# Rescheduling of the modulation matmuls, the sample input projection and the first expert gathers in a two-layer trunk step

A Trainium2 kernel in raw Bass, reviewed for correctness before it was run.

## The reference

~~~python
import math
import jax, jax.numpy as jnp
from jax import lax
import numpy as np
D_MODEL = 1024
BATCH = 1
SEQ = 128
DEPTH = 2
DEC_BATCH = 1
DEC_SEQ = 256
PAST_LEN = 128
GRID_W = 64
Q_BLOCK = 128
ROPE_BASE = 10000.0
NORM_EPS = 1e-6
DIFF_HEADS = 4
DIFF_QK_DIM = 32
DIFF_V_DIM = 2 * DIFF_QK_DIM
MLA_HEADS = 4
MLA_Q_RANK = 256
MLA_KV_RANK = 128
MLA_NOPE_DIM = 64
MLA_ROPE_DIM = 32
MLA_V_DIM = 64
GQA_HEADS = 8
GQA_KV_HEADS = 2
GQA_HEAD_DIM = 64
GQA_GROUP = GQA_HEADS // GQA_KV_HEADS
MIX_WIDTH = DIFF_HEADS * DIFF_V_DIM + MLA_HEADS * MLA_V_DIM + GQA_HEADS * GQA_HEAD_DIM
IN_SIZES = (DIFF_HEADS * 2 * DIFF_QK_DIM, DIFF_HEADS * 2 * DIFF_QK_DIM, DIFF_HEADS * DIFF_V_DIM,
            MLA_Q_RANK, MLA_KV_RANK, MLA_ROPE_DIM,
            GQA_HEADS * GQA_HEAD_DIM, GQA_KV_HEADS * GQA_HEAD_DIM, GQA_KV_HEADS * GQA_HEAD_DIM)
IN_WIDTH = (3 * DIFF_HEADS * 2 * DIFF_QK_DIM - DIFF_HEADS * 2 * DIFF_QK_DIM + DIFF_HEADS * DIFF_V_DIM
            + MLA_Q_RANK + MLA_KV_RANK + MLA_ROPE_DIM
            + GQA_HEADS * GQA_HEAD_DIM + 2 * GQA_KV_HEADS * GQA_HEAD_DIM)
PEER_HEADS = 8
PEER_N_KEYS = 128
PEER_N_EXPERTS = PEER_N_KEYS * PEER_N_KEYS
PEER_KEY_DIM = 256
PEER_TOPK = 16
PEER_BLOCK = 128
kernel_name = "hybrid_diffusion_peer_trunk_step"
def layer_norm(x, g=None, b=None):
    xf = x.astype(jnp.float32)
    mu = xf.mean(-1, keepdims=True)
    var = jnp.square(xf - mu).mean(-1, keepdims=True)
    y = (xf - mu) * lax.rsqrt(var + NORM_EPS)
    if g is not None:
        y = y * g.astype(jnp.float32) + b.astype(jnp.float32)
    return y.astype(x.dtype)
def rms_norm(x, g):
    xf = x.astype(jnp.float32)
    y = xf * lax.rsqrt(jnp.mean(xf * xf, -1, keepdims=True) + NORM_EPS) * g.astype(jnp.float32)
    return y.astype(x.dtype)
def axial_rope(rows, rot_dim):
    t = jnp.arange(rows * GRID_W)
    row = (t // GRID_W).astype(jnp.float32)
    col = (t % GRID_W).astype(jnp.float32)
    n_freq = rot_dim // 4
    inv = ROPE_BASE ** (-jnp.arange(n_freq, dtype=jnp.float32) / n_freq)
    ang = jnp.concatenate([row[:, None] * inv, col[:, None] * inv], axis=-1)
    return jnp.cos(ang), jnp.sin(ang)
def apply_rope(x, cs):
    cos, sin = cs
    half = x.shape[-1] // 2
    shape = (1, cos.shape[0]) + (1,) * (x.ndim - 3) + (half,)
    c = cos.reshape(shape)
    s = sin.reshape(shape)
    x1, x2 = x[..., :half], x[..., half:]
    return jnp.concatenate([x1 * c - x2 * s, x1 * s + x2 * c], axis=-1).astype(x.dtype)
def sweep_queries(fn, *qs):
    B, S = qs[0].shape[:2]
    nb = S // Q_BLOCK
    blocks = tuple(jnp.moveaxis(q.reshape((B, nb, Q_BLOCK) + q.shape[2:]), 1, 0) for q in qs)
    out = lax.map(lambda blk: fn(*blk), blocks)
    out = jnp.moveaxis(out, 0, 1)
    return out.reshape((B, S) + out.shape[3:])
def mixers(h, rope, ctx, lp, lambda_init):
    B, S, _ = h.shape
    proj = h @ lp['w_in']
    offs, acc = [], 0
    for sz in IN_SIZES[:-1]:
        acc += sz
        offs.append(acc)
    a_q, a_k, a_v, m_cq, m_ckv, m_kr, g_q, g_k, g_v = jnp.split(proj, offs, axis=-1)
    a_q = a_q.reshape(B, S, DIFF_HEADS, 2, DIFF_QK_DIM)
    a_k = a_k.reshape(B, S, DIFF_HEADS, 2, DIFF_QK_DIM)
    a_v = a_v.reshape(B, S, DIFF_HEADS, DIFF_V_DIM)
    q_mla = (rms_norm(m_cq, lp['mla_q_norm_g']) @ lp['mla_w_uq']).reshape(
        B, S, MLA_HEADS, MLA_NOPE_DIM + MLA_ROPE_DIM)
    q_nope, q_rope = q_mla[..., :MLA_NOPE_DIM], q_mla[..., MLA_NOPE_DIM:]
    m_ckv = rms_norm(m_ckv, lp['mla_kv_norm_g'])
    g_q = rms_norm(g_q.reshape(B, S, GQA_HEADS, GQA_HEAD_DIM), lp['gqa_q_norm_g'])
    g_k = rms_norm(g_k.reshape(B, S, GQA_KV_HEADS, GQA_HEAD_DIM), lp['gqa_k_norm_g'])
    g_v = g_v.reshape(B, S, GQA_KV_HEADS, GQA_HEAD_DIM)
    own_ctx = (a_k, a_v, m_ckv, m_kr, g_k, g_v)
    if ctx is None:
        keys = own_ctx
    else:
        rope_diff, rope_mla, rope_gqa = rope
        a_q = apply_rope(a_q, rope_diff)
        q_rope = apply_rope(q_rope, rope_mla)
        g_q = apply_rope(g_q, rope_gqa)
        own = (apply_rope(a_k, rope_diff), a_v, m_ckv, apply_rope(m_kr, rope_mla),
               apply_rope(g_k, rope_gqa), g_v)
        keys = tuple(jnp.concatenate([o, cc], axis=1) for o, cc in zip(own, ctx))
    k_a, v_a, ckv_all, kr_all, k_g, v_g = keys
    K = k_a.shape[1]
    dl = lp['diff_lambda'].astype(jnp.float32)
    lam = jnp.exp(jnp.sum(dl[0] * dl[1])) - jnp.exp(jnp.sum(dl[2] * dl[3])) + lambda_init
    scale_a = DIFF_QK_DIM ** -0.5
    def diff_block(qb):
        s = jnp.einsum('bqhcd,bkhcd->bhcqk', qb, k_a).astype(jnp.float32) * scale_a
        p = jax.nn.softmax(s, axis=-1)
        p = p[:, :, 0] - lam * p[:, :, 1]
        return jnp.einsum('bhqk,bkhe->bqhe', p.astype(v_a.dtype), v_a)
    out_a = sweep_queries(diff_block, a_q)
    out_a = (rms_norm(out_a, lp['diff_subln_g']) * (1.0 - lambda_init)).reshape(B, S, DIFF_HEADS * DIFF_V_DIM)
    kv = (ckv_all @ lp['mla_w_ukv']).reshape(B, K, MLA_HEADS, MLA_NOPE_DIM + MLA_V_DIM)
    k_nope, v_m = kv[..., :MLA_NOPE_DIM], kv[..., MLA_NOPE_DIM:]
    scale_b = (MLA_NOPE_DIM + MLA_ROPE_DIM) ** -0.5
    def mla_block(qn, qr):
        s = (jnp.einsum('bqhd,bkhd->bhqk', qn, k_nope)
             + jnp.einsum('bqhr,bkr->bhqk', qr, kr_all)).astype(jnp.float32) * scale_b
        p = jax.nn.softmax(s, axis=-1)
        return jnp.einsum('bhqk,bkhe->bqhe', p.astype(v_m.dtype), v_m)
    out_b = sweep_queries(mla_block, q_nope, q_rope).reshape(B, S, MLA_HEADS * MLA_V_DIM)
    scale_c = GQA_HEAD_DIM ** -0.5
    g_q = g_q.reshape(B, S, GQA_KV_HEADS, GQA_GROUP, GQA_HEAD_DIM)
    def gqa_block(qb):
        s = jnp.einsum('bqhgd,bkhd->bhgqk', qb, k_g).astype(jnp.float32) * scale_c
        p = jax.nn.softmax(s, axis=-1)
        return jnp.einsum('bhgqk,bkhd->bqhgd', p.astype(v_g.dtype), v_g)
    out_c = sweep_queries(gqa_block, g_q).reshape(B, S, GQA_HEADS * GQA_HEAD_DIM)
    mix = jnp.concatenate([out_a, out_b, out_c], axis=-1) @ lp['w_out']
    return mix, own_ctx
def peer_ffn(h, wq, keys, u_tab, v_tab):
    B, S, D = h.shape
    half = PEER_KEY_DIM // 2
    q = (h @ wq).reshape(B, S, PEER_HEADS, 2, half)
    s = jnp.einsum('bshcd,hckd->bshck', q, keys).astype(jnp.float32)
    s_top, i_top = lax.top_k(s, PEER_TOPK)
    cand = (s_top[..., 0, :, None] + s_top[..., 1, None, :]).reshape(B, S, PEER_HEADS, PEER_TOPK * PEER_TOPK)
    best_s, best_i = lax.top_k(cand, PEER_TOPK)
    e1 = jnp.take_along_axis(i_top[..., 0, :], best_i // PEER_TOPK, axis=-1)
    e2 = jnp.take_along_axis(i_top[..., 1, :], best_i % PEER_TOPK, axis=-1)
    experts = e1 * PEER_N_KEYS + e2
    gates = jax.nn.softmax(best_s, axis=-1).astype(h.dtype)
    nb = (B * S) // PEER_BLOCK
    xf = h.reshape(nb, PEER_BLOCK, D)
    ef = experts.reshape(nb, PEER_BLOCK, PEER_HEADS * PEER_TOPK)
    gf = gates.reshape(nb, PEER_BLOCK, PEER_HEADS * PEER_TOPK)
    def block(args):
        xb, eb, gb = args
        u = jnp.take(u_tab, eb, axis=0)
        act = jax.nn.gelu(jnp.einsum('td,tkd->tk', xb, u))
        return jnp.einsum('tk,tkd->td', gb * act, jnp.take(v_tab, eb, axis=0))
    return lax.map(block, (xf, ef, gf)).reshape(B, S, D)
def trunk_layer(x, cond, rope, ctx, lp, lambda_init, alpha):
    mod = jax.nn.silu(cond) @ lp['w_mod'] + lp['b_mod']
    sh1, sc1, g1, sh2, sc2, g2 = jnp.split(mod[:, None, :], 6, axis=-1)
    h = layer_norm(x) * (1.0 + sc1) + sh1
    mix, own_ctx = mixers(h, rope, ctx, lp, lambda_init)
    x = layer_norm(alpha * x + g1 * mix, lp['ln1_g'], lp['ln1_b'])
    h = layer_norm(x) * (1.0 + sc2) + sh2
    ff = peer_ffn(h, lp['peer_wq'], lp['peer_keys'], lp['peer_u'], lp['peer_v'])
    x = layer_norm(alpha * x + g2 * ff, lp['ln2_g'], lp['ln2_b'])
    return x, own_ctx
def setup_inputs(seed: int = 0) -> dict:
    key = jax.random.key(seed)
    ks = jax.random.split(key, 40)
    def nrm(k, shape, scale):
        return jax.random.normal(k, shape, jnp.float32) * scale
    out_scale = (8 * DEPTH) ** -0.25
    L, T, Bd = DEPTH, PAST_LEN, DEC_BATCH
    return {
        'x_prompt': nrm(ks[0], (BATCH, SEQ, D_MODEL), 1.0),
        'x_sample': nrm(ks[1], (DEC_BATCH, DEC_SEQ, D_MODEL), 1.0),
        'c': nrm(ks[2], (DEC_BATCH, D_MODEL), 1.0),
        'cache_diff_k': nrm(ks[3], (Bd, L, T, DIFF_HEADS, 2, DIFF_QK_DIM), 1.0),
        'cache_diff_v': nrm(ks[4], (Bd, L, T, DIFF_HEADS, DIFF_V_DIM), 1.0),
        'cache_mla_ckv': nrm(ks[5], (Bd, L, T, MLA_KV_RANK), 1.0),
        'cache_mla_krope': nrm(ks[6], (Bd, L, T, MLA_ROPE_DIM), 1.0),
        'cache_gqa_k': nrm(ks[7], (Bd, L, T, GQA_KV_HEADS, GQA_HEAD_DIM), 1.0),
        'cache_gqa_v': nrm(ks[8], (Bd, L, T, GQA_KV_HEADS, GQA_HEAD_DIM), 1.0),
        'c_ctx': nrm(ks[9], (D_MODEL,), 1.0),
        'w_mod': nrm(ks[10], (L, D_MODEL, 6 * D_MODEL), 0.5 * D_MODEL ** -0.5),
        'b_mod': nrm(ks[11], (L, 6 * D_MODEL), 0.02),
        'w_in': nrm(ks[12], (L, D_MODEL, IN_WIDTH), D_MODEL ** -0.5),
        'diff_lambda': nrm(ks[13], (L, 4, DIFF_QK_DIM), 0.1),
        'diff_subln_g': 1.0 + nrm(ks[14], (L, DIFF_V_DIM), 0.02),
        'mla_q_norm_g': 1.0 + nrm(ks[15], (L, MLA_Q_RANK), 0.02),
        'mla_kv_norm_g': 1.0 + nrm(ks[16], (L, MLA_KV_RANK), 0.02),
        'mla_w_uq': nrm(ks[17], (L, MLA_Q_RANK, MLA_HEADS * (MLA_NOPE_DIM + MLA_ROPE_DIM)), MLA_Q_RANK ** -0.5),
        'mla_w_ukv': nrm(ks[18], (L, MLA_KV_RANK, MLA_HEADS * (MLA_NOPE_DIM + MLA_V_DIM)), MLA_KV_RANK ** -0.5),
        'gqa_q_norm_g': 1.0 + nrm(ks[19], (L, GQA_HEAD_DIM), 0.02),
        'gqa_k_norm_g': 1.0 + nrm(ks[20], (L, GQA_HEAD_DIM), 0.02),
        'w_out': nrm(ks[21], (L, MIX_WIDTH, D_MODEL), MIX_WIDTH ** -0.5 * out_scale),
        'ln1_g': 1.0 + nrm(ks[22], (L, D_MODEL), 0.02),
        'ln1_b': nrm(ks[23], (L, D_MODEL), 0.02),
        'ln2_g': 1.0 + nrm(ks[24], (L, D_MODEL), 0.02),
        'ln2_b': nrm(ks[25], (L, D_MODEL), 0.02),
        'peer_wq': nrm(ks[26], (L, D_MODEL, PEER_HEADS * PEER_KEY_DIM), D_MODEL ** -0.5),
        'peer_keys': nrm(ks[27], (L, PEER_HEADS, 2, PEER_N_KEYS, PEER_KEY_DIM // 2), (PEER_KEY_DIM // 2) ** -0.5),
        'peer_u': nrm(ks[28], (L, PEER_N_EXPERTS, D_MODEL), D_MODEL ** -0.5),
        'peer_v': nrm(ks[29], (L, PEER_N_EXPERTS, D_MODEL), out_scale),
    }
def reference(x_prompt, x_sample, c, cache_diff_k, cache_diff_v, cache_mla_ckv, cache_mla_krope,
              cache_gqa_k, cache_gqa_v, c_ctx, w_mod, b_mod, w_in, diff_lambda, diff_subln_g,
              mla_q_norm_g, mla_kv_norm_g, mla_w_uq, mla_w_ukv, gqa_q_norm_g, gqa_k_norm_g, w_out,
              ln1_g, ln1_b, ln2_g, ln2_b, peer_wq, peer_keys, peer_u, peer_v):
    alpha = (2 * DEPTH) ** 0.25
    rows = x_sample.shape[1] // GRID_W
    rope = (axial_rope(rows, DIFF_QK_DIM), axial_rope(rows, MLA_ROPE_DIM), axial_rope(rows, GQA_HEAD_DIM))
    ctx_cond = c_ctx[None, :]
    yp, ys = x_prompt, x_sample
    new = [[], [], [], [], [], []]
    for l in range(DEPTH):
        lp = dict(w_mod=w_mod[l], b_mod=b_mod[l], w_in=w_in[l], diff_lambda=diff_lambda[l],
                  diff_subln_g=diff_subln_g[l], mla_q_norm_g=mla_q_norm_g[l], mla_kv_norm_g=mla_kv_norm_g[l],
                  mla_w_uq=mla_w_uq[l], mla_w_ukv=mla_w_ukv[l], gqa_q_norm_g=gqa_q_norm_g[l],
                  gqa_k_norm_g=gqa_k_norm_g[l], w_out=w_out[l], ln1_g=ln1_g[l], ln1_b=ln1_b[l],
                  ln2_g=ln2_g[l], ln2_b=ln2_b[l], peer_wq=peer_wq[l], peer_keys=peer_keys[l],
                  peer_u=peer_u[l], peer_v=peer_v[l])
        lambda_init = 0.8 - 0.6 * math.exp(-0.3 * l)
        yp, ctx_l = trunk_layer(yp, ctx_cond, None, None, lp, lambda_init, alpha)
        for lst, t in zip(new, ctx_l):
            lst.append(t)
        cached = (cache_diff_k[:, l], cache_diff_v[:, l], cache_mla_ckv[:, l], cache_mla_krope[:, l],
                  cache_gqa_k[:, l], cache_gqa_v[:, l])
        ys, _ = trunk_layer(ys, c, rope, cached, lp, lambda_init, alpha)
    new_diff_k = jnp.stack(new[0], axis=1)
    new_diff_v = jnp.stack(new[1], axis=1)
    new_mla_ckv = jnp.stack(new[2], axis=1)
    new_mla_krope = jnp.stack(new[3], axis=1)
    new_gqa_k = jnp.stack(new[4], axis=1)
    new_gqa_v = jnp.stack(new[5], axis=1)
    return (yp, ys, new_diff_k, new_diff_v, new_mla_ckv, new_mla_krope, new_gqa_k, new_gqa_v)
_drawn_inputs = setup_inputs
def setup_inputs(seed=0):
    import zlib
    import numpy as np
    out = dict(_drawn_inputs(seed))
    spreads = {}
    factors = {'cache_diff_k': 3.25,
     'cache_diff_v': 2.993,
     'cache_mla_ckv': 8.0,
     'cache_mla_krope': 8.0,
     'cache_gqa_k': 7.944,
     'cache_gqa_v': 6.623,
     'diff_lambda': 8.0,
     'diff_subln_g': 8.0,
     'mla_q_norm_g': 8.0,
     'mla_kv_norm_g': 2.738,
     'mla_w_uq': 4.944,
     'gqa_q_norm_g': 8.0,
     'gqa_k_norm_g': 8.459}
    for name, (base, spread) in spreads.items():
        noise = np.random.default_rng([zlib.crc32(name.encode()), seed]).standard_normal(out[name].shape)
        drawn = base * np.exp(spread * noise) if base else spread * noise
        out[name] = __import__('jax').numpy.asarray(drawn.astype(out[name].dtype))
    for name, factor in factors.items():
        out[name] = (out[name] * factor).astype(out[name].dtype)
    return out
~~~

## The kernel before

This version passed the check below.

Parts that the change does not touch are left out, as marked.

~~~python
import itertools
import math
from contextlib import ExitStack
import concourse.bass as bass
from concourse import mybir
F32 = mybir.dt.float32
I32 = mybir.dt.int32
U32 = mybir.dt.uint32
ALU = mybir.AluOpType
ACT = mybir.ActivationFunctionType
X = mybir.AxisListType.X
P = 128
D = 1024
KT = D // P
L = 2
PAST = 128
GRID_W = 64
EPS = 1e-6
ALPHA = (2 * L) ** 0.25
N_EXP = 128 * 128
TOPK = 16
R_HEADS = 8
SLOTS = R_HEADS * TOPK
AQ, AK, AV, CQ, CKV, KR, GQ, GK, GV, WIN = 0, 256, 512, 768, 1024, 1152, 1184, 1696, 1824, 1952
CA_K, CA_V, CA_CKV, CA_KR, CA_GK, CA_GV, CA_N = 0, 256, 512, 640, 672, 800, 928
G_Q, G_K, G_SUB, G_KV, G_CQ, G_N = 0, 64, 128, 192, 320, 576
WT = 2048 + 256
IN_T = 8
IN_C = WIN // IN_T
OUT_T = 4
WQ_T = 8
MOD_T = 4
UQ_N = 384
UKV_N = 512
MATS = 20
SCALE = [32 ** -0.5] * 8 + [96 ** -0.5] * 4 + [64 ** -0.5] * 8
RING = 13
WRING = 3
HALF = SLOTS // 2
PART = SLOTS // 4
TOKS = P // PART
STRIP = PART * PART // TOKS
GELU_C = (2 / math.pi) ** 0.5
RROWS = 3
HELD = (1, 5)
BLOCKS = {"P": (0,), "S": (1, 2)}
KEYS = {"P": 1, "S": 3}
KV = 3840
AREA = KV + 4224
def lambda_init(l):
    return 0.8 - 0.6 * math.exp(-0.3 * l)
COST = {"mod": 2.8, "madd": 1.3, "cols": 1.5, "ln1": 5.5, "h_t": 2.5, "win": 6.8, "prep": (1.2, 7, 2.6, 3), "k_t": 2, "q_t": 4, "q_rope": 1.5,
        "qm_t": 1, "cache_t": 2, "kv_mla": 5, "heads": 2, "mix": 1, "wout": 3.6, "ln_x": (2.5, 5.2, 2.5),
        "ln_h": 5.2, "route": 1.5, "topk": 4.7, "pick": (4.4, 6.5, 4.4, 6.5), "fin": (1.3, 6.5, 2.5), "idx_t": 1}
def cost_of(x):
    c = COST[x[0]]
    c = c[x[4]] if type(c) is tuple else c
    return c / len(win_pieces(x[1], x[2])) if x[0] == "win" else c
PREP_PIECES = {"P": 2, "S": 4}
HEAD_TURNS = 3
SOON = 3
WIN_ORDER = (3, 4, 5, 6, 7, 0, 1, 2)
# ... lines 63 to 86 left out
def key_steps(l, s):
# ... lines 88 to 90 left out
    return out + [("kv_mla", l, s, 0, 0)]
def block_steps(l, s, b):
    out = [("q_t", l, s, b, 0), ("q_rope", l, s, b, 0), ("qm_t", l, s, b, 0)]
    out += [("heads", l, s, b, i) for i in range(MATS + HEAD_TURNS)]
    out += [("mix", l, s, b, 0), ("h_t", l, s, b, 1)]
    out += [("wout", l, s, b, n) for n in range(OUT_T)]
    out += [("ln_x", l, s, b, i) for i in range(3)] + [("ln_h", l, s, b, 0), ("h_t", l, s, b, 2)]
    for n in range(WQ_T + 1):
        out += [("route", l, s, b, n)]
        if n >= 2:
            out += [("topk", l, s, b, n - 2)]
        if n - 2 == R_HEADS // 2 - 1:
            out += [("pick", l, s, b, i) for i in (0, 1)]
        if n == WQ_T - 1:
            out += [("idx_t", l, s, b, 0)]
    return out + [("topk", l, s, b, R_HEADS - 1)] + [("pick", l, s, b, i) for i in (2, 3)] + [("idx_t", l, s, b, 1)]
def mod_steps(l, rows_=range(6)):
    return [("mod", l, "", row, c) for row in rows_ for c in range(MOD_T)]
def fill(steps, fillers, after):
    out, todo, due = [], list(fillers), 0
    for x in steps:
        out.append(x)
        due += after.get(x[0], 0)
        out += todo[:int(due)]
        todo, due = todo[int(due):], due % 1
    return out + todo
BEHIND = 4
LEAD = PART + 2 * BEHIND
BLEND = "u" * LEAD + ("vvvv" + "uuuu") * ((SLOTS - LEAD) // 4) + "v" * (SLOTS - (SLOTS - LEAD))
H_BACK = 96
PACE = {"u": 0.5, "v": 1.0}
def weave(l, b, side, beside=()):
    out = []
    cost, done = sum(cost_of(x) for x in side if x not in beside), 0
    count = {"u": 0, "v": 0}
    acts_due = []
    ahead = [0.0] + list(itertools.accumulate(PACE[kind] for kind in BLEND[4:]))
    def gathers_to(n):
        while sum(count.values()) < n:
            at = sum(count.values())
            kind = BLEND[at]
            k = count[kind]
            run = len(BLEND[at:n]) - len(BLEND[at:n].lstrip(kind))
            if kind == "v":
                run = -(-run // 4) * 4
            run = min(run, k // PART * PART + PART - k)
            if kind == "u" and acts_due:
                run = min(run, acts_due[0] - k)
            out.append((kind, l, "", b, (k, run)))
            count[kind] += run
            if acts_due and (count["u"] == acts_due[0] or kind == "v" and count["u"] == SLOTS):
                out.append(("act", l, "", b, acts_due.pop() // PART - 1))
            if kind == "u" and count[kind] % PART == 0:
                out.append(("gelu", l, "", b, count[kind] // PART - 1))
                acts_due.append(count[kind] + BEHIND)
    gathers_to(4)
    for x in side:
        out.append(x)
        done += 0 if x in beside else cost_of(x)
        gathers_to(4 + sum(w <= ahead[-1] * done / cost + 1e-6 for w in ahead[1:]))
    gathers_to(2 * SLOTS)
    return out
def fins(l, b):
    return [("fin", l, "", b, i) for i in range(3)]
def early_mod(x):
    return x[0] == "mod" and (x[1] == 0 or x[3] < 4)
def plan():
    p, s1, s2 = ln1_steps(0, "P", 0), ln1_steps(0, "S", 1), ln1_steps(0, "S", 2)
    win = win_steps(0, "P")
    first = mod_steps(0, (1, 0))
    steps = [("cond", 0, "", 0, 0)] + first[:2] + p[:1] + first[2:] + [("madd", 0, "", 0, 0), ("cols", 0, "", 0, 0)] + p[1:]
    steps += win[:1] + s1[:1] + win[1:2] + s2[:1] + win[2:]
    prompt = key_steps(0, "P") + block_steps(0, "P", 0)
    mix, norm = prompt.index(("mix", 0, "P", 0, 0)), prompt.index(("ln_h", 0, "P", 0, 0))
    cut = prompt.index(("pick", 0, "P", 0, 1)) + 1
    project = prompt.index(("wout", 0, "P", 0, OUT_T - 1)) + 1
    rest = mod_steps(0, (5,)) + mod_steps(1, range(4))
    steps += fill(prompt[:mix], mod_steps(0, (2,)) + [("madd", 0, "", 0, 1)] + mod_steps(0, (3, 4)) + rest[:2],
                  {"k_t": 1, "kv_mla": 1, "q_t": 1, "qm_t": 2, "heads": 0.45})
    steps += prompt[mix:project] + [("madd", 0, "", 0, 2), ("cols", 0, "", 0, 1)] + fill(prompt[project:norm], s1[1:] + s2[1:] + rest[2:4], {"ln_x": 2})
    steps += fill(prompt[norm:cut], rest[4:] + [("madd", 0, "", 0, 3), ("cols", 1, "", 0, 0)], {"route": 1, "topk": 0.5, "pick": 4})
    sample = win_steps(0, "S")
    project = [x for x in sample if x[0] == "win"]
    search = fill(prompt[cut:], project, {"topk": 1, "pick": 2})
    steps += weave(0, 0, search + [x for x in sample if x[0] != "win"] + key_steps(0, "S") + block_steps(0, "S", 1), project)
    steps += weave(0, 1, fins(0, 0) + block_steps(0, "S", 2) + mod_steps(1, (4, 5)) + [("cols", 1, "", 0, 1)])
    steps += weave(0, 2, fins(0, 1) + ln1_steps(1, "P", 0) + win_steps(1, "P") + ln1_steps(1, "S", 1) + key_steps(1, "P") + block_steps(1, "P", 0))
    soon = [("win", 1, "S", n, 0) for n in WIN_ORDER[:SOON]]
    steps += weave(1, 0, fins(0, 2)[:1] + soon + fins(0, 2)[1:] + ln1_steps(1, "S", 2) + win_steps(1, "S") + key_steps(1, "S")
                   + block_steps(1, "S", 1), soon)
    steps += weave(1, 1, fins(1, 0) + block_steps(1, "S", 2))
    steps += weave(1, 2, fins(1, 1)) + fins(1, 2)
    return with_h(steps)
def with_h(steps):
    for i in range(3 * L):
        l, b = divmod(i, 3)
        at = next(j for j, x in enumerate(steps) if x[0] == "h_t" and x[1] == l and x[3:] == (b, 2))
        if i > 0:
            was = divmod(i - 1, 3)
            at = max(at, next(j for j, x in enumerate(steps) if x[0] == "v" and (x[1], x[3]) == was and x[4][0] >= H_BACK))
        assert at < steps.index(("u", l, "", b, (0, 4)))
        steps = steps[:at + 1] + [("h_b", l, "", b, 0)] + steps[at + 1:]
    return steps
def rows_wanted(x):
    kind, l, s, b, e = x
    st = {"P": 0, "S": 1}.get(s, int(b > 0))
    return tuple(16 * l + (2 * r + st if r < 6 else 6 + r) for r in
                 {("ln_x", 0): (2,), ("ln_x", 2): (6, 7), ("fin", 0): (5,), ("fin", 2): (8, 9)}.get((kind, e), ()))
def with_rows(steps):
    def after(i, x):
        kind, l, s, b, e = x
        if kind == "fin":
            return i - 2 if e == 0 else steps.index((kind, l, s, b, 0))
        return steps.index({0: ("wout", l, s, b, OUT_T - 2), 2: ("ln_x", l, s, b, 0)}[e])
    put, released = {}, []
    for i, x in enumerate(steps):
        for j in rows_wanted(x):
            mods = [m for m, y in enumerate(steps) if y[0] == "mod" and y[1] == j // 16 and y[3] == j % 16 // 2]
            if mods and early_mod(steps[mods[-1]]):
                mods = [next(m for m, y in enumerate(steps) if y[0] == "madd" and m > mods[-1])]
            at = max([after(i, x)] + mods[-1:]) + 1
            assert at <= i and (len(released) < RROWS or released[-RROWS] < at), (x, j)
            released.append(i)
            put.setdefault(at, []).append(("row", x[1], "", 0, j))
    return [y for i, x in enumerate(steps) for y in put.get(i, []) + [x]]
STEPS = with_rows(plan())
MODS = [x for x in STEPS if x[0] == "mod"]
EARLY = sum(early_mod(x) for x in MODS)
SUMS = sum(x[0] == "madd" for x in STEPS)
MOD_RING = RING // 2
FIRST = 2 * MOD_T
assert all(early_mod(x) for x in MODS[:EARLY])
def route_banks(e, mm):
    return (mm + 1, mm) if e == 1 else (mm, mm + (e < WQ_T))
def banks_used(x):
# ... lines 226 to 228 left out
    if kind == "heads":
        return int(e < MATS), int(2 <= e < MATS + 2)
    if kind == "route":
        return (e < WQ_T) + (e > 0), 0
    return {"idx_t": (0, 1), "act": (0, 1), "cond": (0, 1), "mod": (1, 0), "cols": (1, 0), "row": (2, 0), "h_t": (0, 2), "k_t": (0, 2), "q_t": (1, 2), "qm_t": (0, 1),
            "cache_t": (0, 2), "kv_mla": (4 + KEYS.get(s, 0), 0), "win": (1, 0), "wout": (1, 0)}.get(kind, (0, 0))
def walk():
# ... lines 236 to 242 left out
GATHERS = [(x[0], (3 * x[1] + x[3]) * SLOTS + x[4][0] + i) for x in STEPS if x[0] in "uv" for i in range(x[4][1])]
def column(i):
    return i // PART * PART + i % 4 * (PART // 4) + i % PART // 4
def spare_slot(what, first):
    kind, l, i = what
    if kind == "wq" and i in HELD:
        return WRING + 3 + HELD.index(i)
    if l > 0 or first > STEPS.index(("topk", 0, "P", 0, R_HEADS - 1)):
        return None
    if kind == "win" and i in WIN_ORDER[3:5]:
        return WRING + WIN_ORDER.index(i) - 3
    if kind == "wq" and i in (3, 7):
        return WRING + 2
    return None
def load_plan():
# ... lines 258 to 260 left out
    for i, (kind, l, s, b, e) in at:
        if kind == "mod" and not early_mod((kind, l, s, b, e)):
            tiles.append([("mod", l, MOD_T * b + e), i, i])
        if kind == "win" and e == win_pieces(l, s)[0]:
            tiles.append([("win", l, b), i, steps_at[kind, l, s, b, win_pieces(l, s)[-1]]])
# ... lines 266 to 269 left out
        if kind == "wout":
            tiles.append([("wout", l, e), i, i])
        if kind == "route" and e in HELD and b > 0:
            next(y for y in tiles if y[0] == ("wq", l, e))[2] = i + 1
        elif kind == "route" and e < WQ_T:
            tiles.append([("wq", l, e), i, i + 1])
        if kind == "route" and e > 0:
            next(y for y in reversed(tiles) if y[0] == ("wq", l, e - 1))[2] = i
    out = []
    ring, turns, used = 0, {}, {}
    for n, tile in enumerate(tiles):
        what, first, last = tile
        slot = spare_slot(what, first)
        if slot is None:
            slot, ring = ring % WRING, ring + 1
        turns[slot] = turns.get(slot, 0) + 1
        issue = 0
        if slot in used:
            issue = used[slot] + 1
        elif slot >= WRING + 2:
            issue = STEPS.index(("wout", 0, "P", 0, 0)) + 1
        used[slot] = last
# ... lines 292 to 298 left out
def trunk_program(nc, t_in, t_out):
    with ExitStack() as ctx:
        def sb(name, shape, dt=F32):
            return ctx.enter_context(nc.sbuf_tensor(name, shape, dt))
        def ps(name, shape):
            return ctx.enter_context(nc.psum_tensor(name, shape, F32))
        def sem(name):
            return ctx.enter_context(nc.semaphore(name))
        expert = sb("expert", [P, RING, D])
        wt = sb("wt", [P, WRING, WT])
        held = sb("held", [P, len(HELD), WT])
        x = sb("x", [P, 3, D])
# ... lines 311 to 344 left out
        ob = ps("ob", [P, 512])
        def cut(t, at, shape):
            n = int(math.prod(shape))
            v = t[:, at:at + n]
# ... lines 349 to 358 left out
        def views(first, last, *shapes):
            out, at = [], first
            for shape in shapes:
                out.append(cut(area, at, shape))
                at += int(math.prod(shape))
            assert at <= last, (at, last)
# ... lines 365 to 368 left out
        qT, rs, rep, cand, cand2, eq, v16, i16f, best, bf, e1 = views(
            KV, AREA, (2, 2, P), (2, 2, P), (2, P), (16, 16), (256,), (4, TOPK, 16), (16, TOPK), (R_HEADS, 2, TOPK),
            (R_HEADS, TOPK), (SLOTS,), (SLOTS,))
        rows = cut(area, KV, (RROWS, D))
        e1_each = cut(area, KV + 3712, (TOKS * SLOTS,))
        e2 = cand2[:, 0:SLOTS]
        dlam = cut(area, 0, (L, P))
        cond_rows = area[0:2 * KT, L * P:L * P + P]
        cond_e = area[0:2 * KT, L * P + P:L * P + 2 * P]
        t1, t2 = tmp[:, 0:640], tmp[:, 640:1280]
        tile_slots = [wt[:, i, :] for i in range(WRING)] + [area[:, KV + i * WIN:KV + (i + 1) * WIN] for i in range(2)]
        tile_slots += [area[:, 0:WT]] + [held[:, i, :] for i in range(len(HELD))]
        first_norm = {1: wide[:, WIN:WIN + D], 2: wide[:, WIN + D:WIN + 2 * D]}
        def mod_place(k):
            if k < FIRST:
                return k, 1
            return (k - FIRST) % MOD_RING, (k - FIRST) // MOD_RING + 2
        def mod_slot(k):
            i = mod_place(k)[0]
            if i == MOD_RING:
                return wide[:, 2048:4096]
            if i > MOD_RING:
                return held[:, i - MOD_RING - 1, 0:2048]
            return expert[:, 2 * i:2 * i + 2, :].rearrange("p a d -> p (a d)")
        const_in = sem("const_in")
# ... lines 394 to 399 left out
        mods_in = sem("mods_in")
        mod_full = sem("mod_full")
        mod_added = sem("mod_added")
        mod_landed = [sem(f"mod_landed{i}") for i in range(FIRST)]
        first_ready = sem("first_ready")
        mods_summed = sem("mods_summed")
        xp_in = sem("xp_in")
        x_in = sem("x_in")
        mm_full = sem("mm_full")
        mm_free = sem("mm_free")
        t_full = sem("t_full")
        t_free = sem("t_free")
# ... lines 412 to 417 left out
        cond_exp = sem("cond_exp")
        cond_silu = sem("cond_silu")
        tok_ready = sem("tok_ready")
        prep_done = sem("prep_done")
        roped = sem("roped")
        kv_stored = sem("kv_stored")
        gate_diff = sem("gate_diff")
        gate_exp = sem("gate_exp")
        topk_done = sem("topk_done")
        idx_ready = sem("idx_ready")
        landed = [sem(f"landed{i}") for i in range(RING)]
        h_placed = sem("h_placed")
        dot_ready = sem("dot_ready")
        tanh_in = sem("tanh_in")
        tanh_out = sem("tanh_out")
        act_ready = sem("act_ready")
        strip_zero = sem("strip_zero")
        strip_part = sem("strip_part")
        strip_ready = sem("strip_ready")
        slot_done = sem("slot_done")
        acc_read = sem("acc_read")
        y_ready = sem("y_ready")
        y_stored = sem("y_stored")
        v_seq = sem("v_seq")
        a_seq = sem("a_seq")
        def counter():
            seen = {}
            def count(name, n=1):
                seen[name] = seen.get(name, 0) + n
                return seen[name]
            return count
        loads, tile_uses = load_plan()
        mm_after = [mm + banks_used(x)[0] for x, mm, _, _ in walk()]
        block = ctx.enter_context(nc.Block())
        @block.sync
        def _(sp):
            for dst, src in ((ident[:], t_in["ident"]), (cond_rows, t_in["cond"])):
                sp.dma_start(dst, src).then_inc(cond_in, 16)
            sp.dma_start(x[:, 0, :], t_in["x_prompt"]).then_inc(xp_in, 16)
            sp.wait_ge(mods_zero, 1)
            for ll in range(L):
                for st in range(2):
                    sp.dma_start(mods[16 * ll + st:16 * ll + 12:2, :], t_in["b_mod"][ll]).then_inc(mods_in, 16)
                sp.dma_start(mods[16 * ll + 12:16 * ll + 16, :], t_in["ln"][ll].rearrange("n c d -> (n c) d")
                             ).then_inc(mods_in, 16)
            sp.wait_ge(mod_full, 5)
            for i, (_, _, ring, n, what) in enumerate(loads):
                if ring == "tile":
                    to, free_at = tile_uses[n][3], tile_uses[n][5]
                    if free_at >= 0:
                        sp.wait_ge(mm_free, mm_after[free_at])
                    src = t_in["w_" + what[0]][what[1], what[2]]
                    sp.dma_start(tile_slots[to][:, 0:src.shape[-1]], src).then_inc(w_in_slot[to], 16)
                if i == WRING - 1:
                    for dst, src in ((x[:, 1, :], t_in["x_sample"][0:P, :]), (x[:, 2, :], t_in["x_sample"][P:2 * P, :])):
                        sp.dma_start(dst, src).then_inc(x_in, 16)
                if i == WRING + 1:
                    for dst, src in ((gain[:], t_in["gain"][0].partition_broadcast(P)),
                                     (dlam, t_in["dlam"].partition_broadcast(P)), (rope[:], t_in["rope"]),
                                     (iota[:], t_in["iota"])):
                        sp.dma_start(dst, src).then_inc(const_in, 16)
                if ring == "cache":
                    if n > 0:
                        end = max(i for i, y in enumerate(STEPS) if y[0] == "wout" and y[1] == n - 1 and y[3] == 2 and y[4] == 0)
                        sp.wait_ge(mm_free, mm_after[end])
                        sp.dma_start(gain[:], t_in["gain"][n].partition_broadcast(P)).then_inc(gain_in, 16)
                    sp.dma_start(cache[:], t_in["cache"][n]).then_inc(cache_in, 16)
            ys = 0
            for b, dst in ((0, t_out["y_prompt"]), (1, t_out["y_sample"][0:P, :]), (2, t_out["y_sample"][P:2 * P, :])):
                ys += 1
                sp.wait_ge(y_ready, ys)
                sp.dma_start(dst, x[:, b, :]).then_inc(y_stored, 16)
            sp.wait_ge(y_stored, 16 * ys)
        @block.gpsimd
        def _(pool):
            table = t_in["experts"].rearrange("e (h d) -> (e h) d", h=2)
            pool.memset(mods[:], 0.0).then_inc(mods_zero, 1)
            for k, (_, l, _, row, c) in enumerate(MODS[:EARLY]):
                if k == FIRST:
                    pool.wait_ge(mm_free, mm_after[tile_uses[WRING + 1][2]])
                if k >= FIRST:
                    was = next(i for i in range(k - 1, -1, -1) if mod_place(i)[0] == mod_place(k)[0])
                    pool.wait_ge(mod_full, was + 1)
                pool.dma_start(mod_slot(k), t_in["w_mod"][l, MOD_T * row + c]).then_inc(mod_landed[mod_place(k)[0]], 16)
                if k == 1:
                    pool.memset(csp[:], 0.0).then_inc(mods_zero, 1)
                if k == FIRST - 1:
                    pool.memset(strip[:], 0.0).then_inc(strip_zero, 1)
            pool.wait_ge(mod_full, EARLY)
            halves = 0
            at_idx = {}
            for (kind, l, s, b, e), mm, t, slot in walk():
                if kind == "idx_t":
                    at_idx[l, b, e] = t
                if kind not in "uv":
                    continue
                k0, n = e
                for k in range(k0, k0 + n):
                    g = slot + k - k0
                    if kind == "u" and k % HALF == 0:
                        halves += 1
                        pool.wait_ge(idx_ready, halves)
                    if kind == "v" and k % HALF == 0:
                        pool.wait_ge(t_free, at_idx[l, b, k // HALF] + 1)
                    if g >= RING:
                        was, i = GATHERS[g - RING]
                        pool.wait_ge(dot_ready if was == "u" else slot_done, i + 1)
                    if kind == "u":
                        at = eidx[:, part(l, b), k:k + 1]
                    else:
                        at = eidx_t[:, part(l, b), column(k):column(k) + 1]
                    pool.indirect_dma_start(expert[:, g % RING, :], None, table, bass.IndirectOffsetOnAxis(at, 0)
                                            ).then_inc(landed[g % RING], 16)
        @block.tensor
        def _(pe):
            n = counter()
            tile = sums = 0
            begun = set()
            w_win = {}
            def mm_bank(u):
                if u >= 2:
                    pe.wait_ge(mm_free, u - 1)
                return mmb[u % 2]
            def t_bank(u):
                if u >= 1:
                    pe.wait_ge(t_free, u)
                return trb
            held_in = {}
            def weights(at_held=None):
                nonlocal tile
                if at_held in held_in:
                    return held_in[at_held]
                at_slot, turn = tile_uses[tile][3:5]
                pe.wait_ge(w_in_slot[at_slot], 16 * turn)
                tile += 1
                if at_held is not None:
                    held_in[at_held] = tile_slots[at_slot]
                return tile_slots[at_slot]
            for (kind, l, s, b, e), mm, t, slot in walk():
                B = BLOCKS.get(s, ())
                NB, KB = len(B), KEYS.get(s, 0)
                K = KB * P
                j = max(b - 1, 0)
                cols = slice(j * P, (j + 1) * P)
                if kind == "cond":
                    pe.wait_ge(cond_in, 32)
                    pe.wait_ge(cond_silu, 1)
                    pe.transpose(t_bank(t)[:, 0:16], cond_rows, ident[0:16, 0:16]).then_inc(t_full, 1)
                if kind == "mod":
                    k = n("mods") - 1
                    early = early_mod((kind, l, s, b, e))
                    if k == 0:
                        pe.wait_ge(t_free, 1)
                    if early:
                        if sums > 0:
                            pe.wait_ge(mods_summed, sums)
                        at_mod, turn = mod_place(k)
                        pe.wait_ge(mod_landed[at_mod], 16 * turn)
                        w, at_c, fresh = mod_slot(k), e * 256, e // 2 not in begun
# ... lines 577 to 581 left out
                    for kt in range(KT):
                        q = 32 * (kt % 4)
                        m = pe.matmul((acc if early else bank)[q:q + 32, at_c:at_c + 256], csp[:, kt, at:at + 32],
                                      w[:, kt * 256:(kt + 1) * 256],
                                      start=fresh and kt < 4, stop=kt >= 4, skip_group_check=True)
                    m.then_inc(mod_full if early else mm_full, 1)
                if kind == "madd":
                    sums += 1
                    begun = set()
                if kind == "cols":
                    pe.wait_ge(mods_summed, sums)
                    if n("mods", 0) > EARLY:
                        pe.wait_ge(mod_added, n("mods", 0) - EARLY)
                    bank = mm_bank(mm)
                    at = 16 * l + 6 * e
# ... lines 597 to 600 left out
                if kind == "row":
                    pe.wait_ge(mods_summed, sums)
                    if n("mods", 0) > EARLY:
                        pe.wait_ge(mod_added, n("mods", 0) - EARLY)
                    for half in range(2):
                        pe.matmul(mm_bank(mm + half)[:], sel[:, e:e + 1].to_broadcast([P, P]),
# ... lines 607 to 641 left out
                if kind == "k_t":
                    pe.wait_ge(prep_done, n("prep"))
                    pe.wait_ge(mm_free, mm)
                    p = proj(b)
                    bank = t_bank(t)
# ... lines 647 to 668 left out
                if kind == "qm_t":
                    if s == "S":
                        pe.wait_ge(roped, n("roped"))
                    else:
                        pe.wait_ge(mm_free, mm)
                    bank = t_bank(t)
                    for h in range(4):
# ... lines 676 to 696 left out
                if kind == "heads":
                    if e == 0:
                        pe.wait_ge(mm_free, mm)
                        pe.wait_ge(t_free, t)
                        at_mm, at_t = {}, {}
# ... lines 702 to 714 left out
                    def turns(m, u):
                        bank = t_bank(u)
                        pe.wait_ge(mm_free, at_mm[m] + 1)
                        for kb in range(KB):
                            tr = pe.transpose(bank[:, kb * P:(kb + 1) * P], E[:, m % 2, kb * P:(kb + 1) * P], ident[:])
# ... lines 720 to 731 left out
                    def outputs(m):
# ... lines 733 to 735 left out
                        for kb in range(KB):
                            o = pe.matmul(ob[:, (m % 8) * 64:(m % 8) * 64 + 64],
                                          ET[:, m % 2, kb * P:(kb + 1) * P], values(m, kb),
                                          start=kb == 0, stop=kb == KB - 1)
                        if m % 8 == 7 or m == MATS - 1:
                            o.then_inc(o_full, 1)
                    if e < MATS:
# ... lines 743 to 745 left out
                    if e >= 3:
                        outputs(e - 3)
                if kind == "route":
                    if e == 0:
                        pe.wait_ge(t_free, t)
# ... lines 751 to 761 left out
                    def scored():
                        use, w = at_wq[e - 1]
                        bank = mm_bank(at_s)
                        pe.wait_ge(mm_free, use + 1)
                        for i in range(2):
                            m = pe.matmul(bank[:, i * P:(i + 1) * P], qT[:, (e - 1) % 2, i, :],
# ... lines 768 to 792 left out
                if kind == "v":
                    k0, cnt = e
                    for k in range(k0, k0 + cnt, 4):
# ... lines 796 to 804 left out
                        for half, i in itertools.product(range(2), range(4)):
                            cs = slice(half * 512, half * 512 + 512)
                            if half == 0:
                                pe.wait_ge(landed[(g + i) % RING], 16 * ((g + i) // RING + 1))
                            m = pe.matmul(acc[32 * i:32 * i + 32, cs], strip[:, q % 2, i, at:at + 32],
                                          expert[:, (g + i) % RING, cs], start=k < 4, stop=False,
                                          skip_group_check=True)
                            if half == 1:
                                m.then_inc(slot_done, 1)
        @block.scalar
        def _(act):
# ... lines 816 to 819 left out
            def mm_copy(dst, src_of, u):
                act.wait_ge(mm_full, n("mm_full"))
                act.activation(dst, src_of(mmb[u % 2]), ACT.Copy).then_inc(mm_free, 1)
            def weigh(src, buf):
                for q in range(TOKS):
# ... lines 825 to 835 left out
            for (kind, l, s, b, e), mm, t, slot in walk():
                B = BLOCKS.get(s, ())
                NB, KB = len(B), KEYS.get(s, 0)
                K = KB * P
                j = max(b - 1, 0)
                cols = slice(j * P, (j + 1) * P)
                if kind == "cond":
                    bank = t_wait(t)
# ... lines 844 to 846 left out
                if (kind, l, s) == ("k_t", 0, "P"):
                    act.wait_ge(lam_dots, 2 * L)
                    act.activation(small[:, 8:8 + 2 * L], small[:, 0:2 * L], ACT.Exp).then_inc(lam_exp, 1)
                if kind == "mod" and not early_mod((kind, l, s, b, e)):
                    n("mm_full")
                    act.wait_ge(mod_added, n("mods"))
                    if mm > 0:
                        act.wait_ge(mm_free, mm)
                    act.sem_inc(mm_free, 1)
                if kind == "row":
                    k = n("rows") - 1
                    if k >= RROWS:
                        act.wait_ge(rows_used, k - RROWS + 1)
                    for half in range(2):
                        mm_copy(rows[:, k % RROWS, half * 512:half * 512 + 512], lambda bk: bk[:], mm + half)
                if kind == "cols":
                    mm_copy(mod_t[:, l, e], lambda bk: bk[:, 0:4 * KT].rearrange("p (a c) -> p a c", c=4), mm)
                    at_cols[l, e] = mm
                if kind == "h_t" and e != 1:
                    act.wait_ge(mm_free, at_cols[l, e // 2] + 1)
                    c = mod_t[:, l, e // 2]
                    st = int(b > 0)
# ... lines 869 to 889 left out
                if kind == "k_t":
                    bank = t_wait(t)
                    act.activation(kdT[:, :, cols], bank[:, 0:256].rearrange("p (a c) -> p a c", a=2), ACT.Copy)
                    act.activation(kgT[:, cols], bank[:, 256:384], ACT.Copy)
                    act.activation(ckvT[:, cols], bank[:, 384:512], ACT.Copy).then_inc(t_free, 1)
                    bank = t_wait(t + 1)
                    for h in range(4):
# ... lines 897 to 929 left out
                if kind == "heads":
# ... lines 931 to 937 left out
                    if 0 <= m < MATS:
                        act.wait_ge(nmax_ready, n("nmax"))
                        act.activation(E[:, m % 2, 0:K], mmb[at_mm[m] % 2][:, 0:K], ACT.Exp, bias=neg_max[:, m:m + 1],
                                       accum_out=row_sum[:, m:m + 1]).then_inc(mm_free, 1)
                    if 2 <= e < MATS + 2:
                        turned(e - 2, t)
                if kind == "wout" and e == 0 and s == "P":
                    act.wait_ge(prep_done, n("prep_out", 0))
                    act.wait_ge(mm_free, mm)
                    p = proj(b)
                    for name, c0, c1 in (("diff_k", AK, AV), ("diff_v", AV, CQ), ("mla_ckv", CKV, KR),
# ... lines 949 to 993 left out
        def _(v):
# ... lines 995 to 1057 left out
            def row():
                k = n("row") - 1
                v.wait_ge(mm_free, at_row[k] + 2)
                return rows[:, k % RROWS, :]
            at_idx_t = at_act_t = None
# ... lines 1063 to 1096 left out
            for (kind, l, s, b, e), mm, t, slot in walk():
                B = BLOCKS.get(s, ())
                NB, KB = len(B), KEYS.get(s, 0)
                K = KB * P
# ... lines 1101 to 1111 left out
                if kind == "madd":
                    v.wait_ge(mod_full, n("early", 0))
                    if full > 0:
                        v.wait_ge(mm_full, full)
# ... lines 1116 to 1139 left out
                if kind == "prep":
                    if e != 2:
                        v.wait_ge(mm_free, at_win[{0: 4, 1: 7, 3: 2}[e]] + 1)
                    at = 58 + 2 * max(b - 1, 0)
                    two = small[:, at:at + 2]
# ... lines 1145 to 1164 left out
                if kind == "q_rope" and s == "S":
                    v.wait_ge(mm_free, mm)
                    rotate(qm.rearrange("p (h d) -> p h d", d=96)[:, :, 64:96], 4, 16, rope[:, b - 1, 0:64])
                    v.sem_inc(roped, 1)
# ... lines 1169 to 1202 left out
                if kind == "ln_x":
                    y = tok[:]
                    if e == 0:
                        v.wait_ge(mm_free, mm)
                        link(v.tensor_tensor(y, y, row(), ALU.mult))
                        link(v.scalar_tensor_tensor(out=y, in0=x[:, b, :], scalar=ALPHA, in1=y,
# ... lines 1209 to 1223 left out
                if kind == "topk":
                    v.wait_ge(mm_free, at_scores[e] + 1)
                    halves = [(i, 2 * e + i, rs[:, e % 2, i, :]) for i in range(2)]
                    for i, c, sc in halves:
# ... lines 1228 to 1288 left out
                if kind == "u":
# ... lines 1290 to 1292 left out
                    for k in range(k0, k0 + cnt):
                        g = slot + k - k0
                        r = g % RING
                        v.wait_ge(landed[r], 16 * (g // RING + 1))
                        v.tensor_tensor_reduce(expert[:, r, :], expert[:, r, :], hb[:], 1.0, 0.0,
                                               ALU.mult, ALU.add, dots[:, k:k + 1]).then_inc(dot_ready, 1)
# ... lines 1299 to 1335 left out
N_CONST = 4
_OUTS = (("y_prompt", (P, D)), ("y_sample", (2 * P, D)), ("diff_k", (L, P, 256)), ("diff_v", (L, P, 256)),
# ... lines 1338 to 1355 left out
def kernel(x_prompt, x_sample, c, cache_diff_k, cache_diff_v, cache_mla_ckv, cache_mla_krope,
# ... lines 1357 to 1362 left out
    A = np.asarray
# ... lines 1364 to 1370 left out
    arrays = {
        "ident": np.eye(P, dtype=np.float32),
        "iota": np.tile(np.arange(TOPK, dtype=np.float32), (P, 1)),
# ... lines 1374 to 1393 left out
    t_in = {k: nc.dram_tensor(f"in_{k}", v.shape, F32, kind="ExternalInput").ap() for k, v in arrays.items()}
    t_out = {k: nc.dram_tensor(f"out_{k}", shape, F32, kind="ExternalOutput").ap() for k, shape in _OUTS}
# ... lines 1396 to 1403 left out
~~~

## The change

The change moves row 4 of layer 1's modulation into the early group, which streams through the expert ring and accumulates in `acc`. Fewer weight tiles then have to pass through the main tile ring during the gather phases. The early modulation steps are respread over the prompt's `ln_x`, `route` and `topk` steps, layer 1's first `cols` moves into the second weave, and the sample's eight input-projection steps run two behind each remaining prompt `topk`. On the Pool queue, modulation loads start in steps as the prompt projection tiles drain. Each early gather waits only for the last modulation load that used its own ring rows.

~~~diff
--- before.py
+++ after.py
@@ -152,9 +152,9 @@
     return out
 def fins(l, b):
     return [("fin", l, "", b, i) for i in range(3)]
 def early_mod(x):
-    return x[0] == "mod" and (x[1] == 0 or x[3] < 4)
+    return x[0] == "mod" and (x[1] == 0 or x[3] < 5)
 def plan():
     p, s1, s2 = ln1_steps(0, "P", 0), ln1_steps(0, "S", 1), ln1_steps(0, "S", 2)
     win = win_steps(0, "P")
     first = mod_steps(0, (1, 0))
@@ -163,18 +163,18 @@
     prompt = key_steps(0, "P") + block_steps(0, "P", 0)
     mix, norm = prompt.index(("mix", 0, "P", 0, 0)), prompt.index(("ln_h", 0, "P", 0, 0))
     cut = prompt.index(("pick", 0, "P", 0, 1)) + 1
     project = prompt.index(("wout", 0, "P", 0, OUT_T - 1)) + 1
-    rest = mod_steps(0, (5,)) + mod_steps(1, range(4))
+    rest = mod_steps(0, (5,)) + mod_steps(1, range(5))
     steps += fill(prompt[:mix], mod_steps(0, (2,)) + [("madd", 0, "", 0, 1)] + mod_steps(0, (3, 4)) + rest[:2],
                   {"k_t": 1, "kv_mla": 1, "q_t": 1, "qm_t": 2, "heads": 0.45})
-    steps += prompt[mix:project] + [("madd", 0, "", 0, 2), ("cols", 0, "", 0, 1)] + fill(prompt[project:norm], s1[1:] + s2[1:] + rest[2:4], {"ln_x": 2})
-    steps += fill(prompt[norm:cut], rest[4:] + [("madd", 0, "", 0, 3), ("cols", 1, "", 0, 0)], {"route": 1, "topk": 0.5, "pick": 4})
+    steps += prompt[mix:project] + [("madd", 0, "", 0, 2), ("cols", 0, "", 0, 1)] + fill(prompt[project:norm], rest[2:5] + s1[1:] + rest[5:7] + s2[1:] + rest[7:10], {"ln_x": 10 / 3 + 0.01})
+    steps += fill(prompt[norm:cut], rest[10:] + [("madd", 0, "", 0, 3)], {"route": 1, "topk": 0.5, "pick": 0.01})
     sample = win_steps(0, "S")
     project = [x for x in sample if x[0] == "win"]
-    search = fill(prompt[cut:], project, {"topk": 1, "pick": 2})
+    search = fill(prompt[cut:], project, {"topk": 2})
     steps += weave(0, 0, search + [x for x in sample if x[0] != "win"] + key_steps(0, "S") + block_steps(0, "S", 1), project)
-    steps += weave(0, 1, fins(0, 0) + block_steps(0, "S", 2) + mod_steps(1, (4, 5)) + [("cols", 1, "", 0, 1)])
+    steps += weave(0, 1, fins(0, 0) + block_steps(0, "S", 2) + [("cols", 1, "", 0, 0)] + mod_steps(1, (5,)) + [("cols", 1, "", 0, 1)])
     steps += weave(0, 2, fins(0, 1) + ln1_steps(1, "P", 0) + win_steps(1, "P") + ln1_steps(1, "S", 1) + key_steps(1, "P") + block_steps(1, "P", 0))
     soon = [("win", 1, "S", n, 0) for n in WIN_ORDER[:SOON]]
     steps += weave(1, 0, fins(0, 2)[:1] + soon + fins(0, 2)[1:] + ln1_steps(1, "S", 2) + win_steps(1, "S") + key_steps(1, "S")
                    + block_steps(1, "S", 1), soon)
@@ -459,9 +459,9 @@
                 for st in range(2):
                     sp.dma_start(mods[16 * ll + st:16 * ll + 12:2, :], t_in["b_mod"][ll]).then_inc(mods_in, 16)
                 sp.dma_start(mods[16 * ll + 12:16 * ll + 16, :], t_in["ln"][ll].rearrange("n c d -> (n c) d")
                              ).then_inc(mods_in, 16)
-            sp.wait_ge(mod_full, 5)
+            sp.wait_ge(mod_full, FIRST - 1)
             for i, (_, _, ring, n, what) in enumerate(loads):
                 if ring == "tile":
                     to, free_at = tile_uses[n][3], tile_uses[n][5]
                     if free_at >= 0:
@@ -492,19 +492,21 @@
         def _(pool):
             table = t_in["experts"].rearrange("e (h d) -> (e h) d", h=2)
             pool.memset(mods[:], 0.0).then_inc(mods_zero, 1)
             for k, (_, l, _, row, c) in enumerate(MODS[:EARLY]):
-                if k == FIRST:
-                    pool.wait_ge(mm_free, mm_after[tile_uses[WRING + 1][2]])
+                if FIRST <= k <= FIRST + 2:
+                    pool.wait_ge(mm_free, mm_after[tile_uses[WRING - 1 + k - FIRST][2]])
                 if k >= FIRST:
                     was = next(i for i in range(k - 1, -1, -1) if mod_place(i)[0] == mod_place(k)[0])
                     pool.wait_ge(mod_full, was + 1)
                 pool.dma_start(mod_slot(k), t_in["w_mod"][l, MOD_T * row + c]).then_inc(mod_landed[mod_place(k)[0]], 16)
                 if k == 1:
                     pool.memset(csp[:], 0.0).then_inc(mods_zero, 1)
                 if k == FIRST - 1:
                     pool.memset(strip[:], 0.0).then_inc(strip_zero, 1)
-            pool.wait_ge(mod_full, EARLY)
+            mod_after = {}
+            for k in range(EARLY):
+                mod_after[mod_place(k)[0]] = k + 1
             halves = 0
             at_idx = {}
             for (kind, l, s, b, e), mm, t, slot in walk():
                 if kind == "idx_t":
@@ -518,8 +520,10 @@
                         halves += 1
                         pool.wait_ge(idx_ready, halves)
                     if kind == "v" and k % HALF == 0:
                         pool.wait_ge(t_free, at_idx[l, b, k // HALF] + 1)
+                    if g < RING and g // 2 < MOD_RING:
+                        pool.wait_ge(mod_full, mod_after[g // 2])
                     if g >= RING:
                         was, i = GATHERS[g - RING]
                         pool.wait_ge(dot_ready if was == "u" else slot_done, i + 1)
                     if kind == "u":
~~~

## The check

The check is the build for the chip, then a run in the instruction-level simulator with its race detector on. The run must end, and the outputs must be finite and agree with the reference within bounds. The ways it can end:

A. it passes
B. a data race: two accesses to the same memory (SBUF, PSUM or DRAM) that nothing orders, a PSUM bank conflict among them
C. a semaphore race: a wait that different increments can meet, or an increment or clear that is not ordered with a wait and can change what the wait sees
D. deadlock or hang: instructions wait on each other for ever, whether the build finds the cycle, the simulator stops, or the run times out
E. NaN or inf turns up in an output or on the way
F. wrong values: finite, but they differ from the reference by more than the check allows
G. a read of memory that was never written or still holds another tile's data, or an access out of bounds
H. the build refuses the kernel: no space, an operand or instruction that the hardware rules do not allow, or a check of the builder such as low-precision accumulation
I. the chip stops the program with an error

## The review, before the run

**Early modulation ring (Pool, PE).** EARLY becomes 24 + 20 = 44. Loads k = 8..43 use places 0..5 six times each, so `mod_after` is 39..44 for places 0..5. Gathers g = 0..11 wait for these values before overwriting rows 2i and 2i+1. g = 12 uses a row no modulation load touched, and it follows g = 11, which waited for 44. `mod_full` is raised only by PE in order. Safe.

**New Pool waits at k = 8, 9, 10.** They wait on `mm_free` for prompt projection tiles 2, 3 and 4. Those steps precede modulation 8 on PE and need only SP loads and the first eight modulations, whose loads Pool issues before these waits, so there is no cycle. `sp.wait_ge(mod_full, FIRST - 1)` needs seven modulations, fed by Pool's first eight unconditional loads. Safe.

**`acc`.** PE waits on `mods_summed` before each early modulation once `sums > 0`. With `cols(1,0)` moved, its own wait for the fourth sum no longer comes before the first `v` matmuls. Those matmuls need a strip built from Vector's gelu output. Vector issues that after the fourth `madd`, so the order survives transitively.

**`mods` and `mod_t`.** `cols(1,0)` comes after `madd` 3 with no late modulation yet counted, so its `mods_summed` wait suffices. `cols(1,1)` follows row 5 and waits on `mod_added`. Both precede the layer 1 `h_t` steps that read them.

**Fill counts.** Ten fillers at 3.343 per `ln_x` give 3 + 3 + 4. In the next fill 8 of 15 items land inside, and the other 7 follow `pick` 1, still ahead of the weave. The row asserts still hold.

**Weight tile slots: the least trusted place.** `search = fill(prompt[cut:], project, {"topk": 2})` moves the sample `win` steps, and `load_plan` derives slots from step positions. `prompt[cut:]` is route 6, topk 4, route 7, topk 5, idx_t 0, route 8, topk 6, topk 7, pick 2, pick 3, idx_t 1.

- Before, one `win` followed each topk, so the fourth (n = 6) came after topk 7 and the fifth (n = 7) after pick 2.
- Now tiles 3, 4 follow topk 4; 5, 6 follow topk 5; 7, 0 follow topk 6; 1, 2 follow topk 7. The fills total 8 in both versions, which fits one step per tile.

For layer 0's `win` tiles 6 and 7, `spare_slot` refuses a spare slot only if `first > STEPS.index(("topk", 0, "P", 0, R_HEADS - 1))`. Its key `("win", l, i)` does not tell prompt from sample. Sample tiles 6 and 7 are now first used before topk 7. They match `i in WIN_ORDER[3:5]` and get slots 3 and 4.

Those slots are `area[:, KV + i * WIN : ...]`, columns 3840–5792 and 5792–7744. The same columns hold `rows` (3840–6912) and the routing views `qT`, `rs`, `rep`, `cand`, `cand2`, `eq`, `v16`, `i16f`, `best`, `bf`, `e1` (3840–7552). All of these are live between the prompt's projection and the end of its search.

The load time is no better. The slot is in `used`, so `issue = used[slot] + 1`, just after the prompt's own tile 6 or 7. SP waits only for that tile's `mm_free` and then writes the region. A later known writer is Scalar's `mm_copy(rows[:, k % RROWS, ...])` for the prompt's `ln_x`, followed by routing writes to `qT`, `rs` and `cand`. None of the visible waits around these involves `w_in_slot[3]` or `w_in_slot[4]`. Only PE's `weights()` waits on them, much later at the sample's `win`.

If the accesses happened not to overlap, the tile would still be overwritten by gate rows and scores. Projection columns 1464–1951 of the sample (part of GQ, plus GK and GV) would then be finite but wrong.

**Remaining doubt.** Part of `load_plan` is not shown and could hold an assertion. Nothing visible rejects the overlap.

Chances: A 6%, B 76%, C 1%, D 3%, E 1%, F 9%, G 1%, H 2%, I 1%.

Forecast: B

## The result

The version produced NaN or inf.

~~~text
NonfiniteError: unnamed has 15262 nonfinite elements, 48.86654713114754%
~~~

## The repair

A later version passed the same check. Against the failing version:

~~~diff
--- before.py
+++ after.py
@@ -243,19 +243,19 @@
 GATHERS = [(x[0], (3 * x[1] + x[3]) * SLOTS + x[4][0] + i) for x in STEPS if x[0] in "uv" for i in range(x[4][1])]
 def column(i):
     return i // PART * PART + i % 4 * (PART // 4) + i % PART // 4
 def spare_slot(what, first):
     kind, l, i = what
     if kind == "wq" and i in HELD:
         return WRING + 3 + HELD.index(i)
     if l > 0 or first > STEPS.index(("topk", 0, "P", 0, R_HEADS - 1)):
         return None
-    if kind == "win" and i in WIN_ORDER[3:5]:
+    if kind == "win" and i in WIN_ORDER[3:5] and first < STEPS.index(("mix", 0, "P", 0, 0)):
         return WRING + WIN_ORDER.index(i) - 3
     if kind == "wq" and i in (3, 7):
         return WRING + 2
     return None
 def load_plan():
     at = list(enumerate(STEPS))
     steps_at = {x: i for i, x in at}
     tiles = []
     for i, (kind, l, s, b, e) in at:
~~~

## Why

The fault is that a moved step silently changed a buffer assignment. `search = fill(prompt[cut:], project, {"topk": 2})` places two sample projection steps behind each remaining prompt `topk`, where the old line placed one behind each `topk` and two behind each `pick`.

If layer 0's sample tiles have one step each and run in `WIN_ORDER`, the positions can be counted. In the old order tiles 3, 4, 5 follow topk 4, 5, 6, and tile 6 follows topk 7. In the new order 3, 4 follow topk 4; 5, 6 follow topk 5; and 7, 0 follow topk 6. Sample tiles 6 and 7 are now first used before topk 7.

`spare_slot` decides by position. Its only guard on time is `first > STEPS.index(("topk", 0, "P", 0, R_HEADS - 1))`, and the key `("win", l, i)` does not say prompt or sample. Tiles 6 and 7 are `WIN_ORDER[3:5]`, so the sample's tiles now receive slots 3 and 4, which had served only the prompt's tiles.

Those slots are `area[:, KV + i * WIN:KV + (i + 1) * WIN]`, columns 3840–5792 and 5792–7744. `rows` covers 3840–6912, and the routing views from `qT` to `e1` cover 3840–7552.

The slot has been used, so `issue = used[slot] + 1` makes the load due just after the prompt's own tile. That is before the prompt's `ln_x` rows and its routing. Those steps then write over the loaded weights. `weights()` waits only for `w_in_slot`, which the early load has already raised, so PE multiplies by whatever now lies there.

The message fits this. 15262 / 0.48866547 is 31232, which is 128 × 244, and 244 is `IN_C`. A 1952-column tile is eight such slices. The simulator therefore most likely stopped at a [128, 244] operand or result of an input projection. A load that landed late and damaged the rows or scores instead would have left finite weights in the tile.

The repair adds `and first < STEPS.index(("mix", 0, "P", 0, 0))` to the `win` case. The prompt's projection steps come before that step and keep the spare slots. The sample's come after it, fail the test, and take `ring % WRING`, in `wt`, an allocation of its own. This cures the overlap rather than silencing the check.

It is the only line that differs, so the rest of the change is shown to pass this check: the 44 early modulations, the staged Pool waits, `mod_after`, `FIRST - 1` and the moved `cols`.

Some points remain open. The lines that write the routing views are left out, so the source of the nonfinite values is not settled: they may be stored as such, or be large finite values that overflow in the product. 15262 is 119 × 128 + 30, so the damage is not a whole number of columns. It is also not settled which of the two tiles was met first, or why no race was reported for the early load against the later writes.

## On a chip

Yes: the weights are overwritten in SBUF before PE reads them, so the sample's projection would come out wrong or nonfinite on a chip too, with no wait to prevent it. This rests on the slot arithmetic and waits in the code, and on loads being issued in order of `issue`, which the left-out end of `load_plan` would show; no chip run is shown.

## The review in hindsight

The review found the cause. It counted the sample tiles against topk 7, saw that `spare_slot` cannot tell prompt from sample, and worked out the overlap of columns 3840–7744 with `rows` and the routing views. The repair confirms exactly that.

It chose another letter. The step that went wrong is the one from the absence of a visible wait on `w_in_slot[3]` or `w_in_slot[4]` to a data race between the DMA write and the row copies. The run reported no race, so it does not bear out the missing order. By its own account the load is due just after the prompt's tile, and the row copies come later, so the read of overwritten weights, which it named as the fallback, needed no missing order.

It then called the result "finite but wrong" and gave E 1%, with no line closing that point. The shown code does not establish that a slice of `area` used as routing scratch is finite or moderate in size as weights. The lines that fill those views are left out, so the fair conclusion was to divide the chance between E and F rather than rule E out.

## What to carry to other kernels

When buffer slots are derived from step positions, a pure reordering can also be a change of memory layout: recompute every slot choice whose guard compares step indices, and check that the guard names the lifetime it relies on. A tile loaded early into shared scratch satisfies its landing semaphore even after later writers have destroyed it. When a nonfinite count comes with a percentage, divide to get the element count and factor it; here 128 × 244 pointed to the projection.
